# A change to a kernel

A Trainium2 kernel in raw Bass. Each change is traced through the code before it is run; then its result is given, and at the end why.

## The inputs

From the reference program:

~~~python
D_MODEL = 1024
BATCH = 1
SEQ = 256
DEPTH = 2
DEC_BATCH = 1
DEC_SEQ = 64
PAST_LEN = 512
CHUNK = 64
N_EVEN = (DEPTH + 1) // 2
N_ODD = DEPTH // 2
EPS = 1e-6
A_HEADS = 8
A_HEAD_DIM = 64
A_W = A_HEADS * A_HEAD_DIM
IDX_HEADS = 4
IDX_DIM = 64
TOPK_MAX = 256
Q_BLOCK = 64
N_BUCKETS = 32
MAX_DISTANCE = 128
B_HEADS = 4
B_KEY_DIM = 64
B_VAL_DIM = 128
B_KW = B_HEADS * B_KEY_DIM
B_VW = B_HEADS * B_VAL_DIM
B_GATE_RANK = 16
B_GATE_TAU = 16.0
C_HEADS = 8
C_HEAD_DIM = 128
C_W = C_HEADS * C_HEAD_DIM
CONV_WIDTH = 4
CONV_CH = 3 * C_W
D_FF = 2816
EVEN_SIZES = (A_W, A_W, A_W, IDX_HEADS * IDX_DIM, IDX_DIM, IDX_HEADS, B_KW, B_KW, B_VW, B_VW, B_GATE_RANK)
EVEN_IN = 3 * A_W + IDX_HEADS * IDX_DIM + IDX_DIM + IDX_HEADS + 2 * B_KW + 2 * B_VW + B_GATE_RANK
ODD_SIZES = (CONV_CH, C_W, C_HEADS, C_HEADS)
ODD_IN = CONV_CH + C_W + 2 * C_HEADS
kernel_name = 'streaming_dsa_gla_gdn_macaron_step'
~~~

The reference program's inputs, by name, type and shape:

~~~text
x_prompt: float32 [1, 256, 1024]
x_sample: float32 [1, 64, 1024]
cache_attn_k: float32 [1, 1, 512, 8, 64]
cache_attn_v: float32 [1, 1, 512, 8, 64]
cache_idx_k: float32 [1, 1, 512, 64]
state_gla: float32 [1, 1, 4, 64, 128]
state_delta: float32 [1, 1, 8, 128, 128]
state_conv: float32 [1, 1, 3, 3072]
ffn_norm: float32 [2, 2, 1024]
ffn_w_gate: float32 [2, 2, 1024, 2816]
ffn_w_up: float32 [2, 2, 1024, 2816]
ffn_w_down: float32 [2, 2, 2816, 1024]
mix_norm: float32 [2, 1024]
ev_w_in: float32 [1, 1024, 3412]
ev_q_norm: float32 [1, 64]
ev_k_norm: float32 [1, 64]
rel_bias: float32 [32, 8]
ev_gate_w2: float32 [1, 16, 256]
ev_gate_b2: float32 [1, 256]
ev_gla_norm: float32 [1, 128]
ev_w_out: float32 [1, 1024, 1024]
od_w_in: float32 [1, 1024, 4112]
od_conv_w: float32 [1, 4, 3072]
od_a_log: float32 [1, 8]
od_dt_bias: float32 [1, 8]
od_norm: float32 [1, 128]
od_w_out: float32 [1, 1024, 1024]
~~~

## The kernel

This version passes the check below. Parts that the changes do not touch are left out, as marked.

~~~python
from contextlib import ExitStack
import concourse.bass as bass
from concourse import mybir
ALU = mybir.AluOpType
ACT = mybir.ActivationFunctionType
F32 = mybir.dt.float32
F32R = mybir.dt.float32r
AX = mybir.AxisListType.X
P = 128
D = 1024
KT = D // P
TP, TS = 256, 64
T = TP + TS
ARENA_N = 52968
RB_N = 29300
CH = 64
NCH = T // CH
PAST = 512
FF = 2816
FT = FF // P
# ... lines 21 to 26 left out
IDX_H, IDX_D, IDX_PAIRS = 4, 64, 2
# ... lines 28 to 31 left out
C_H, C_D, C_PAIRS = 8, 128, 4
N_BUCKETS, MAX_DIST = 32, 128
REL0 = NK_S - 1
REL_N = 640
EV = {}
# ... lines 37 to 41 left out
EV_LOADS = [[(EV["qi"], 128), (EV["qi"] + 128, 128)], [(EV["ki"], 68), (EV["ab"], 16)]]
# ... lines 43 to 46 left out
N_EV = 2 * len(EV_LOADS)
OD_TILES = list(range(8, 16)) + list(range(0, 8)) + list(range(16, 32))
N_OD = len(OD_TILES)
GU_FFN = [0, 22 + 14, 22 + 14 + 22, 22 + 14 + 22 + 22 + 16]
GU_EV = 22
GU_OD = 80
# ... lines 53 to 57 left out
def bucket_runs():
    def bucket(rel):
        n, half = abs(rel), N_BUCKETS // 2
# ... lines 61 to 73 left out
def build(nc, I, O):
    with ExitStack() as ctx:
        def sb(name, shape):
            return ctx.enter_context(nc.sbuf_tensor(name, shape, F32))
        def sem(name):
            return ctx.enter_context(nc.semaphore(name))
# ... lines 80 to 83 left out
        def place(name, *dims):
            at = placed[0]
            n_ = 1
            for d in dims:
                n_ *= d
            placed[0] = at + (n_ + 7) // 8 * 8
            assert placed[0] <= ARENA_N
            return nc.alloc_sbuf_tensor_at(name, [P, *dims], F32, offset=arena_at + 4 * at), at
        def rounded(name, at, *dims):
            return nc.alloc_sbuf_tensor_at(name, [P, *dims], F32R, offset=arena_at + 4 * at)
# ... lines 94 to 100 stand in the diff
        ones, _ = place("ones", P)
        cols, _ = place("cols", 226)
        rs, _ = place("rs", 1280)
        oT = hT[:, :, :]
        h_hi = rounded("h_hi", hT_at, KT, T)
# ... lines 106 to 111 stand in the diff
        def banks(b, m, n):
            return PS[:, b * 512:(b + m) * 512].rearrange("p (a c) -> p a c", a=m)[:, :, 0:n]
        def view(t, at, *dims):
            n = 1
            for d in dims:
                n *= d
            flat = t[:, at:at + n]
            if len(dims) == 1:
                return flat
            names = "abcd"[:len(dims)]
            return flat.rearrange(f"p ({' '.join(names)}) -> p {' '.join(names)}",
                                  **{n_: d for n_, d in zip(names, dims)})
# ... lines 124 to 126 left out
        qbd = view(RA, 0, NCH, A_PAIRS, P)
        qibd = view(RA, 2560, NCH, IDX_PAIRS, P)
        pT = view(RA, 3840, 5, 512)
# ... lines 130 to 135 stand in the diff
        e_b = view(RA, 3840 + 1920, 2, T)
        dwi = view(RA, 6400, 10, CH)
        n = SPLIT_N
        rstd = view(RB, n, T); n += T
# ... lines 140 to 160 left out
        bd_at = n
# ... lines 162 to 165 left out
        kwtok = view(RB, n, 3, 68); n += 204
# ... lines 167 to 170 left out
        qm = view(RB, n, B_PAIRS, T); n += 640
# ... lines 172 to 177 stand in the diff
        ktok = view(RB, 0, 3, 512)
        rX3 = view(RB, l_at, 2, 256)
        rX2 = view(RB, l_at + 512, 2, 192)
        rYS = view(RB, l_at + 896, 2, NK_S)
        rY1 = view(RB, l_at + 2048, 2, 128)
# ... lines 183 to 190 left out
        Dm = view(RB, n, NCH, C_PAIRS, P); n += 2560
# ... lines 192 to 198 stand in the diff
        colG = view(RB, n, 2, NCH, C_PAIRS); n += 40
# ... lines 200 to 221 left out
        Rr = view(RA, 6144, C_PAIRS, P)
        S_odd = view(RA, 0, C_H, P)
        S_sample = view(RA, 1024, C_H, P)
# ... lines 225 to 232 stand in the diff
        gated = view(rs, 640, 2, T)
# ... lines 234 to 241 left out
        def growv(i):
            return rows8[:, i, :]
# ... lines 244 to 247 left out
        C_FFN, C_MIX, C_GLA, C_OD, C_B2, C_QN, C_KN = 0, 32, 48, 49, 50, 52, 53
        C_CONV, C_ST = 54, 150
        gu_loaded = [sem("gu_loaded0"), sem("gu_loaded1")]
        dn_loaded = [sem("dn_loaded0"), sem("dn_loaded1")]
        gu_half, gu_done = sem("gu_half"), sem("gu_done")
        dn_half, dn_done = sem("dn_half"), sem("dn_done")
# ... lines 254 to 260 stand in the diff
        params_in, x_in, caches_in, small_in, out_sem = (sem(s) for s in (
            "params_in", "x_in", "caches_in", "small_in", "out_sem"))
        pool_step, dve_step, act_step = sem("pool_step"), sem("dve_step"), sem("act_step")
        pro_pe, pro_evac = sem("pro_pe"), sem("pro_evac")
        scratch = nc.dram_tensor("bias_rows", (A_H, CH, REL_N), F32, kind="Internal").ap()
        def gu_source(n):
# ... lines 267 to 273 left out
            if GU_EV <= n < GU_EV + len(EV_LOADS):
                tiles = EV_LOADS[n - GU_EV]
# ... lines 276 to 297 left out
        def halves_before(f, c):
            return 2 * ((FT + KT) * f + c)
        def gu_free(n):
# ... lines 301 to 307 stand in the diff
                    return lo_done, halves_before(f, FT + n - DN_FFN[f] + 1)
            return dn_done, n + 1
        X_FFN = [0, 16, 24, 40]
# ... lines 311 to 321 stand in the diff
                 "vt_evac t1 u1_pe u1_evac bm y_pe y_evac t_pe u_pe t_upd u_upd cs_pe cs_evac eg qe ks_pe r_ready "
                 "vn_pe vn_evac o_pe s_pe s_upd osq osum orecip orstd osp zt og states ds_in gexp spread")
        o = {k: sem("od_" + k) for k in names.split()}
        block = ctx.enter_context(nc.Block())
        @block.sync
        def _(sp):
            def load_gu(n):
                if n >= 2:
                    sp.wait_ge(*gu_free(n - 2))
                for dst, src in gu_source(n):
                    sp.dma_start(dst, src).then_inc(gu_loaded[n % 2], 16)
# ... lines 333 to 360 left out
            sp.dma_start(kcn, I["cache_attn_k"][0, 0].rearrange("(t p) h d -> p t (h d)", p=P)).then_inc(caches_in, 16)
            sp.dma_start(vcache, I["cache_attn_v"][0, 0].rearrange("(t p) h d -> p t (h d)", p=P)).then_inc(caches_in, 16)
            sp.dma_start(ipn, I["cache_idx_k"][0, 0].rearrange("(t p) d -> p t d", p=P)).then_inc(caches_in, 16)
            sp.dma_start(Sg5,
                         I["state_gla"][0, 0].rearrange("(a b) d e -> a (b d) e", b=2).rearrange("a q e -> q a e")).then_inc(caches_in, 16)
            sp.dma_start(w2[0:B_RANK, :], I["ev_gate_w2"][0]).then_inc(caches_in, 16)
            ffn(0, GU_EV)
            for l in range(2, len(EV_LOADS)):
                load_gu(GU_EV + l)
            load_dn(DN_EV)
            load_dn(DN_EV + 1)
            load_gu(GU_FFN[1])
            load_gu(GU_FFN[1] + 1)
            load_dn(DN_EV + 2)
            load_dn(DN_EV + 3)
# ... lines 376 to 385 stand in the diff
            load_dn(DN_OD + 1)
            load_gu(GU_FFN[3])
            load_gu(GU_FFN[3] + 1)
            load_dn(DN_OD + 2)
            load_dn(DN_OD + 3)
            ffn(3, None)
        @block.tensor
        def _(pe):
            mm, tr = pe.matmul, pe.transpose
# ... lines 395 to 408 left out
            def norm(r):
                if r == 0:
                    pe.wait_ge(pro_evac, 7)
                    for k in range(KT):
                        if k % 2 == 0:
                            pe.wait_ge(sq_done, k // 2 + 1)
                        ins = mm(bank(6, T), ones[:, :], squares[:, k, :], start=(k == 0), stop=(k == KT - 1))
                else:
                    pe.wait_ge(total_ready, r)
                    ins = mm(bank(6, T), ones[:, :], total, start=True, stop=True)
                ins.then_inc(norm_sum, 1)
            def block_product(out, slot, at, hi, lo, first, last):
                w_hi, w_lo = w_parts[:, slot, 0, at:at + P], w_parts[:, slot, 1, at:at + P]
# ... lines 422 to 456 left out
            def project_out(base_dn, base_x):
                for m in range(KT):
# ... lines 459 to 461 left out
                    pe.wait_ge(x_upd, base_x + 1 + m)
                    for k in range(KT):
# ... lines 464 to 478 stand in the diff
                pe.wait_ge(caches_in, 16 * 5)
                for p in range(A_PAIRS):
                    for kt in range(4):
                        ins = tr(bank(p)[:, kt * P:(kt + 1) * P], kcn[:, kt, p * P:(p + 1) * P], ident[:, :])
                    ins.then_inc(s["kct_pe"], 1)
                for kt in range(4):
# ... lines 485 to 494 stand in the diff
                        raw_scores_x()
# ... lines 496 to 498 left out
                        raw_scores_y()
# ... lines 500 to 506 stand in the diff
                        gate()
# ... lines 508 to 511 left out
                pe.wait_ge(s["pv_evac"], 5)
                project_out(DN_EV, X_EV)
            def key_token_rows():
                pe.wait_ge(s["ev_evac"], T_KI + 1)
# ... lines 516 to 518 left out
                ins.then_inc(s["kw_pe"], 1)
            def raw_scores_x():
                pe.wait_ge(s["idx_prep"], 1)
                for b, bk in ((3, 4), (2, 5)):
# ... lines 523 to 552 stand in the diff
                    pe.wait_ge(squared, p + 1)
                    ins = mm(bank(4 + p, T), halves[:, :], sqE[:, p, :], start=True, stop=True)
                ins.then_inc(done, 1)
            def gate():
                pe.wait_ge(s["qk_recip"], 2)
                for j in range(2):
                    ins = mm(bank(4 + j, T), w2[0:B_RANK, j * P:(j + 1) * P], pr[0:B_RANK, T_AB, :], start=True, stop=True)
                ins.then_inc(s["gate_pe"], 1)
# ... lines 561 to 606 left out
            def attention():
# ... lines 608 to 669 left out
                scores(4)
# ... lines 671 to 685 stand in the diff
                        gate_rows(0)
# ... lines 687 to 699 left out
                value_rows((4,))
# ... lines 701 to 706 stand in the diff
                    for c in range(NCH):
                        at = (w * NCH + c) * 8
                        ins = tr(bank(6)[0:CH, at:at + 8], growv(2 + w)[0:C_H, c * CH:(c + 1) * CH], ident[0:C_H, 0:C_H])
# ... lines 710 to 821 left out
            def recurrence():
# ... lines 823 to 866 left out
                for t in range(24):
                    if t == 0:
                        pe.wait_ge(o["s_upd"], NCH)
                    b, at = (t // 4, t % 4) if t < 16 else (6 + (t - 16) // 4, t % 4)
# ... lines 871 to 894 left out
        def _(sc):
            act_ = sc.activation
            steps = [0]
            def link(ins):
                steps[0] += 1
                ins.then_inc(act_step, 1)
                sc.wait_ge(act_step, steps[0])
            def copy(out, in_, scale=1.0):
                return act_(out, in_, ACT.Copy, scale=scale)
# ... lines 904 to 930 left out
            def split_gate_up(f, slot, c, i):
# ... lines 932 to 945 left out
                for j in range(2):
                    copy(w_parts[:, slot, 0, j * 1024:(j + 1) * 1024], gu[:, slot, j * 1024:(j + 1) * 1024])\
                        .then_inc(hi_done, 1)
            def split_down(f, slot, m, i):
# ... lines 950 to 953 left out
                else:
                    sc.wait_ge(gu_done, GU_FFN[f] + FT - 1 + m)
# ... lines 956 to 961 stand in the diff
                    act_(tanh_g[:, slot, :], gated[:, slot, :], ACT.Tanh, scale=0.5).then_inc(tanh_done, 1)
                if f == 0:
                    sc.wait_ge(pro_evac, 7)
                    for j in range(4):
                        act_(squares[:, 2 * j:2 * j + 2, :], xT[:, 2 * j:2 * j + 2, :], ACT.Square).then_inc(sq_done, 1)
                sc.wait_ge(x_upd, x_base + 2)
                for k in range(KT):
                    copy(h_hi[:, k, :], xT[:, k, :], cols[:, gain + k:gain + k + 1]).then_inc(h_hi_done, 1)
# ... lines 970 to 982 left out
                    split_down(f, 1, 1, i)
# ... lines 984 to 989 stand in the diff
                sc.wait_ge(s["kct_pe"], 5)
# ... lines 991 to 999 stand in the diff
                            copy(dst, bank(t % 4, T).rearrange("p (c t) -> p c t", t=CH)).then_inc(s["ev_evac"], 1)
# ... lines 1001 to 1020 stand in the diff
                            act_(sqE[:, p, :], pr[:, T_K + p, :], ACT.Square).then_inc(s["ksq"], 1)
                        sc.wait_ge(s["qk_recip"], 1)
                        act_(rs[:, 0:4 * T], rs[:, 0:4 * T], ACT.Sqrt).then_inc(s["qk_rstd"], 1)
                    if l == 11:
                        sc.wait_ge(s["qk_recip"], 2)
                        act_(rs[:, 0:4 * T], rs[:, 0:4 * T], ACT.Sqrt).then_inc(s["qk_rstd"], 1)
                sc.wait_ge(s["g_neg"], 1)
# ... lines 1028 to 1079 left out
                turned(3)
                exps(4)
# ... lines 1082 to 1087 stand in the diff
                        if t >= 4:
                            sc.wait_ge(o["conv"], t - 3)
                        copy(qp[:, t % 4, 3:259], bank(t % 4, TP))
                        copy(qp[:, t % 4, 262:326], bank(t % 4)[:, TP:T]).then_inc(o["evac"], 1)
                    else:
                        copy(zT[:, t - 24, :], bank(t % 4, T)).then_inc(o["evac"], 1)
                def silu_tanh(t):
# ... lines 1095 to 1097 left out
                    act_(th2[:, t % 2, :], cring[:, t % 4, :], ACT.Tanh, scale=0.5).then_inc(o["th"], 1)
                def square(g):
# ... lines 1100 to 1102 left out
                    act_(sq4, group(g), ACT.Square).then_inc(o["sq"], 1)
# ... lines 1104 to 1117 stand in the diff
                        sc.wait_ge(o["cols_ready"], 1)
                        act_(egc, colG[:, 0, :, :], ACT.Exp).then_inc(o["gexp"], 1)
                    if t in (6, 8):
                        half = t // 2 - 3
                        sc.wait_ge(o["row_pe"], half + 1)
                        act_(expG[:, 4 * half:4 * half + 4, :], banks(4, 4, T), ACT.Exp).then_inc(o["eg"], 1)
# ... lines 1124 to 1190 left out
            def epilogue():
                for i in range(3):
                    n_ = P if i < 2 else TS
                    for half in range(2):
                        sc.wait_ge(pro_pe, 7 + 2 * i + half + 1)
# ... lines 1196 to 1200 left out
            even()
# ... lines 1202 to 1208 stand in the diff
            epilogue()
        @block.vector
        def _(ve):
            tt, ts, stt, cp = ve.tensor_tensor, ve.tensor_scalar, ve.scalar_tensor_tensor, ve.tensor_copy
            steps = [0]
            def link(ins):
                steps[0] += 1
                ins.then_inc(dve_step, 1)
                ve.wait_ge(dve_step, steps[0])
            def mean_square_recip(r):
                ve.wait_ge(norm_sum, r + 1)
# ... lines 1220 to 1230 stand in the diff
                    w = slice(j * raw.shape[2] // 2, (j + 1) * raw.shape[2] // 2)
                    ve.wait_ge(hi_done, halves_before(f, c) + 1 + j + 4 * i)
                    tt(w_parts[:, slot, 1, w], half, w_parts[:, slot, 0, w].bitcast(F32), ALU.subtract).then_inc(lo_done, 1)
            def ffn(f, gain):
                act_hi_32 = act_hi[:, :].bitcast(F32)
                mids = (2 * FT + KT) * f
                def activate(slot, c, i):
# ... lines 1238 to 1249 left out
                    cp(act_hi[:, cols_], gated[:, slot, :]).then_inc(act_mid, 1)
                    ve.wait_ge(act_mid, mids + 2 + 2 * c + 4 * i)
                    tt(act_lo[:, cols_], gated[:, slot, :], act_hi_32[:, cols_], ALU.subtract).then_inc(act_split, 1)
                def residual(slot, m, i):
                    ve.wait_ge(dn_done, DN_FFN[f] + 1 + m + 2 * i)
                    tt(tanh_g[:, slot, :], bank(4 + slot, T), rstd, ALU.mult).then_inc(act_mid, 1)
                    ve.wait_ge(act_mid, mids + 2 * FT + 1 + m + 2 * i)
                    xm = xf[:, m * T:(m + 1) * T] if type(i) is int else xf[:, bass.ds(2 * T * i + T * m, T)]
# ... lines 1258 to 1264 stand in the diff
                mean_square_recip(NORM_FFN[f])
                activate(0, 0, 0)
                with ve.Fori(0, FT // 2 - 1) as i:
# ... lines 1268 to 1283 left out
            def residual(base_dn):
                for m in range(KT):
                    ve.wait_ge((dn_half, dn_done)[m % 2], half_count(base_dn, m))
                    tt(xT[:, m, :], bank(4 + m % 2, T), xT[:, m, :], ALU.add).then_inc(x_upd, 1)
            def half_count(base_dn, m):
                if m % 2:
# ... lines 1290 to 1298 stand in the diff
                for par in range(2):
                    h = slice(par * IDX_D, (par + 1) * IDX_D)
# ... lines 1301 to 1303 left out
                ins.then_inc(s["idx_prep"], 1)
                ve.wait_ge(s["kw_pe"], 1)
# ... lines 1306 to 1315 left out
                tt(dwi, istk.unsqueeze(1).to_broadcast([P, 10, CH]),
                   wcol.rearrange("p c a -> p (c a)").unsqueeze(2).to_broadcast([P, 10, CH]), ALU.mult)\
                    .then_inc(s["dwi_ready"], 1)
# ... lines 1319 to 1322 left out
                def penalty(pen, work):
                    ts(pen[0:CH, :], work, TAKEN, -BIG, ALU.not_equal, ALU.mult)
# ... lines 1325 to 1342 stand in the diff
                    ve.wait_ge(summed, 1)
                    link(ts(view(rs, 0, 4, T), banks(4, 4, T), 1.0 / A_D, EPS, ALU.mult, ALU.add))
                    ve.reciprocal(rs[:, 0:4 * T], rs[:, 0:4 * T]).then_inc(s["qk_recip"], 1)
                left = TOP_S // 8 - TOP_P // 8
# ... lines 1347 to 1353 stand in the diff
                        ins = stt(qbd[h, :, p, par * CH:(par + 1) * CH],
                                  pr[h, T_Q + p, :].rearrange("p (c t) -> p c t", t=CH), cols[h, C_QN:C_QN + 1],
                                  rs[h, p * T:(p + 1) * T].rearrange("p (c t) -> p c t", t=CH), ALU.mult, ALU.mult)
                        ins.then_inc(s["q_ready"], 1)
                ve.wait_ge(s["q_ready"], 8)
# ... lines 1359 to 1379 left out
                tt(gdm.rearrange("p a (c t) -> p (a c) t", t=CH), g4, g4[:, :, CH // 2:CH // 2 + 1].to_broadcast([P, 10, CH]),
                   ALU.subtract)
# ... lines 1382 to 1388 stand in the diff
                    for p in range(B_PAIRS):
# ... lines 1390 to 1394 left out
                stt(qm, pr[:, T_QB:T_QB + 2, :], B_K ** -0.5, gdm, ALU.mult, ALU.mult).then_inc(s["bds_ready"], 1)
# ... lines 1396 to 1483 left out
            def odd():
                g = [growv(i)[0:C_H, :] for i in range(4)]
# ... lines 1486 to 1492 stand in the diff
                link(ts(g[3], g[3], 1.0, None, ALU.add))
# ... lines 1494 to 1500 left out
                def conv(t):
# ... lines 1502 to 1509 left out
                    for j in range(1, 4):
                        at = C_CONV + 24 * j + tile_
# ... lines 1512 to 1515 left out
                def silu(t):
                    ve.wait_ge(o["th"], t + 1)
                    part, h = OD_TILES[t] // 8, OD_TILES[t] % 8
# ... lines 1519 to 1660 left out
            ve.sem_inc(x_upd, 2)
            ve.sem_inc(act_done, 2)
            ve.sem_inc(act_split, 2)
            split(0, gu, 0, 0, 0)
            ffn(0, C_FFN)
# ... lines 1666 to 1672 stand in the diff
        def _(po):
            steps = [0]
            def link(ins):
                steps[0] += 1
                ins.then_inc(pool_step, 1)
                po.wait_ge(pool_step, steps[0])
            def store(dst, src):
                po.dma_start(dst, src).then_inc(out_sem, 16)
# ... lines 1681 to 1708 left out
            def squares_of(r, x_base):
                for k in range(KT):
                    po.wait_ge(x_upd, x_base - KT + k + 3)
# ... lines 1712 to 1714 left out
                    else:
                        ins = po.tensor_tensor(total, xT[:, k, :], xT[:, k, :], ALU.mult)
# ... lines 1717 to 1732 stand in the diff
                store(O[f"s_attn_{name}"][0, 0].rearrange("p h d -> p (h d)"), tok[0:TS, 2, :])
# ... lines 1734 to 1737 left out
            po.wait_ge(x_upd, X_FFN[1] + 2)
# ... lines 1739 to 1752 left out
            for i in range(6):
                m = 1 << i
                part = lev[:, i, :].rearrange("p (n r) -> p n r", r=2 * m)[:, :, 0:m]
# ... lines 1756 to 1761 left out
                    link(ins)
# ... lines 1763 to 1768 stand in the diff
                for c in range(NCH):
# ... lines 1770 to 1803 left out
    ins = {name: nc.dram_tensor(f"in_{name}", arrays[f"in_{name}"].shape, F32, kind="ExternalInput").ap()
           for name in INPUTS}
# ... lines 1806 to 1809 left out
~~~

## The check

Each version is built for the chip and then run in the instruction-level simulator with its race detector on. The run must end, and the outputs must be finite and agree with the reference within bounds. A version can fail by a data race, a semaphore race, a deadlock, NaN or inf, wrong values, a read of memory that it has not written, or a refusal by the build. The simulator fills memory that was never written with NaN and refuses most reads of bytes that still belong to an earlier tile.

## Change 1, to the kernel above

~~~diff
--- before.py
+++ after.py
@@ -94,7 +94,7 @@
         xT, _ = place("xT", KT, T)
         hT, hT_at = place("hT", KT, T)
         gu, _ = place("gu", 2, 2048)
-        dn, _ = place("dn", 2, FT * 128)
+        dn, dn_at = place("dn", 2, FT * 128)
         RA, RA_at = place("RA", 7040)
         RB, RB_at = place("RB", RB_N)
         ident, _ = place("ident", P)
@@ -106,6 +106,7 @@
         act_hi = rounded("act_hi", RA_at, FT * T)
         h_lo = rounded("h_lo", RB_at, KT, T)
         act_lo = rounded("act_lo", RB_at + KT * T, FT * T)
+        w_mix = rounded("w_mix", dn_at, 2, 2, KT * P)
         w_parts = rounded("w_parts", RB_at + (KT + FT) * T, 2, 2, FT * P)
         def bank(b, n=512, at=0):
             return PS[:, b * 512 + at:b * 512 + at + n]
@@ -130,6 +131,7 @@
         workX = view(RA, 3840, 256)
         workY = view(RA, 3840 + 256, 576)
         sqE = view(RA, 3840 + 1280, 4, T)
+        h32_even = view(RA, 3840, KT, T)
         gx = view(RA, 3840, 2, T)
         gx2 = view(RA, 3840 + 640, 2, T)
         e_mid_n = view(RA, 3840 + 1280, 2, T)
@@ -172,6 +174,7 @@
         pen3 = view(RB, n, 256); n += 256
         pen1 = view(RB, n, 128); n += 128
         assert n <= SPLIT_N, n
+        h_lo_even = rounded("h_lo_even", RB_at + bd_at, KT, T)
         vtok = view(RB, high_at + 2048, 3, 512)
         penS = view(RB, high_at + 2048 + 1536, NK_S)
         pen2 = view(RB, high_at + 2048 + 1536 + NK_S, 192)
@@ -192,7 +195,6 @@
         lev = view(RB, n, 6, P); n += 768
         maskI = view(RB, n, P); n += P
         maskS = view(RB, n, P); n += P
-        wab = view(RB, n, 8, 16); n += 128
         rows8 = view(RB, n, 4, T); n += 4 * T
         gl = view(RB, n, C_H, NCH); n += C_H * NCH
         es8 = view(RB, n, C_H, NCH); n += C_H * NCH
@@ -225,8 +227,11 @@
         sqO = view(RA, 2048, 512)
         zth = view(RA, 2560, 8, T)
         cring = view(RA, 0, 4, 323)
-        sq4 = view(RA, 2560, 4 * T)
-        th2 = view(RA, 3840, 2, 323)
+        sq4 = view(RA, 1292, 4 * T)
+        th2 = view(RA, 2572, 2, 323)
+        wab = view(RA, 3224, KT, 40)
+        h32_odd = view(RA, 0, KT, T)
+        h_lo_odd = rounded("h_lo_odd", RA_at + 4480, KT, T)
         vbx = pr[:, T_VB:T_VB + 4, :].rearrange("p a b -> p (a b)").rearrange("p (a c e) -> p a c e", a=2, e=P)
         ytok = view(RA, 0, 3, D)
         tanh_g = view(rs, 0, 2, T)
@@ -254,7 +259,8 @@
         x_upd = sem("x_upd")
         scaled, tanh_done, act_mid, act_done, act_split = (sem(s) for s in (
             "scaled", "tanh_done", "act_mid", "act_done", "act_split"))
-        hi_done, lo_done, h_hi_done = sem("hi_done"), sem("lo_done"), sem("h_hi_done")
+        hi_done, lo_done, h_hi_done, h_made = sem("hi_done"), sem("lo_done"), sem("h_hi_done"), sem("h_made")
+        mix_hi, mix_lo, mix_half = sem("mix_hi"), sem("mix_lo"), sem("mix_half")
         sq_done, total_ready, norm_sum, norm_recip, norm_rstd, h_ready = (sem(s) for s in (
             "sq_done", "total_ready", "norm_sum", "norm_recip", "norm_rstd", "h_ready"))
         consts = sem("consts")
@@ -301,7 +307,9 @@
             for f in range(4):
                 if GU_FFN[f] <= n < GU_FFN[f] + FT:
                     return lo_done, halves_before(f, n - GU_FFN[f] + 1)
-            return gu_done, n + 1
+            return mix_lo, mix_halves(n) + 4
+        def mix_halves(n):
+            return 4 * (n - GU_EV) if n < GU_OD else 2 * N_EV + 4 * (n - GU_OD)
         def dn_free(n):
             for f in range(4):
                 if DN_FFN[f] <= n < DN_FFN[f] + KT:
@@ -311,11 +319,11 @@
         X_EV, X_OD = 8, 32
         NORM_FFN = [0, 2, 3, 5]
         NORM_EV, NORM_OD = 1, 4
-        names = ("ev_evac kct_pe kct_evac kw_pe kw_evac idx_prep rawX rawX_used combX combX_used rawY rawY_used combY "
-                 "combY_used dwi_ready qsq ksq qsum ksum qk_recip qk_rstd q_ready k_ready gate_pe gate_used g_neg "
-                 "g_ln g_args g_exps bds_ready zero_q zero_bd ktr ktok_evac vtr vtok_evac ga_pe abd_ready vp_pe vp_evac "
+        names = ("ev_evac kct_pe kct_evac kw_pe kw_evac idx_prep raw raw_used comb "
+                 "comb_used dwi_ready qsq ksq qsum ksum qk_recip qk_rstd q_ready k_ready gate_pe gate_used g_neg "
+                 "g_ln g_args g_exps bds_ready zero ktr ktok_evac vtr vtok_evac ga_pe abd_ready vp_pe vp_evac "
                  "kl_pe kl_evac su_pe sg_ready go_pe go_evac gsq gsum grecip grstd sil_t ob_ready qk_pe l_done nmx "
-                 "exps_done p_ready pt_pe pt_evac pv_pe pv_evac bias_out bias_in zero_qi")
+                 "exps_done p_ready pt_pe pt_evac pv_pe pv_evac bias_out bias_in")
         s = {k: sem("ev_" + k) for k in names.split()}
         names = ("evac ab_in ab_pe conv th silu zero_v masks g1 g2 g_rows col_pe cols_ready row_pe "
                  "row_used dexp sq sum recip rstd kq_ready kk_pe kk_used kt_evac vt_pe "
@@ -376,10 +384,13 @@
             ffn(1, GU_FFN[2])
             sp.wait_ge(x_upd, X_FFN[1] + 2)
             sp.wait_ge(out_sem, 16 * 8)
-            sp.dma_start(wab, I["od_w_in"][0].rearrange("(k p) c -> p k c", p=P)[:, :, 4 * D:4 * D + 16])\
-              .then_inc(o["ab_in"], 16)
             sp.dma_start(Sd[:, 1, :, :], I["state_delta"][0, 0].rearrange("h d e -> d h e")).then_inc(o["ds_in"], 16)
             ffn(2, GU_OD)
+            sp.wait_ge(x_upd, X_OD + 2)
+            for j in range(2):
+                c0 = 4 * D + C_H * j
+                sp.dma_start(wab[:, :, 32 * j:32 * j + C_H],
+                             I["od_w_in"][0].rearrange("(k p) c -> p k c", p=P)[:, :, c0:c0 + C_H]).then_inc(o["ab_in"], 16)
             for l in range(2, 16):
                 load_gu(GU_OD + l)
             load_dn(DN_OD)
@@ -464,15 +475,22 @@
                         ins = mm(bank(4 + m % 2, T), dn[:, n % 2, k * 256 + (m % 2) * P:k * 256 + (m % 2) * P + P],
                                  oT[:, k, :], start=(k == 0), stop=(k == KT - 1))
                     ins.then_inc((dn_half, dn_done)[m % 2], 1)
-            def project_in(n, t, widths, evac):
-                pe.wait_ge(gu_loaded[n % 2], 32 * (n // 2 + 1))
+            def project_in(n, t, h_lo_, evac):
                 for j in range(2):
                     if t + j >= 4:
                         pe.wait_ge(evac, t + j - 3)
                     for k in range(KT):
-                        ins = mm(bank((t + j) % 4, T)[0:widths[j], :],
-                                 gu[:, n % 2, k * 256 + j * P:k * 256 + j * P + widths[j]], hT[:, k, :],
-                                 start=(k == 0), stop=(k == KT - 1))
+                        if k % 4 == 0:
+                            pe.wait_ge(mix_lo, mix_halves(n) + 2 * j + k // 4 + 1)
+                        if t + j == 0:
+                            pe.wait_ge(h_ready, KT * (NORM_EV if n < GU_OD else NORM_OD) + k + 1)
+                        w_hi, w_lo = (w_mix[:, j, part, k * P:(k + 1) * P] for part in range(2))
+                        out = bank((t + j) % 4, T)
+                        mm(out, w_hi, h_hi[:, k, :], start=(k == 0), stop=False)
+                        mm(out, w_hi, h_lo_[:, k, :], start=False, stop=False)
+                        ins = mm(out, w_lo, h_hi[:, k, :], start=False, stop=(k == KT - 1))
+                        if k == 3:
+                            ins.then_inc(mix_half, 1)
                     ins.then_inc((gu_half, gu_done)[j], 1)
             def even():
                 pe.wait_ge(x_upd, X_EV + 2)
@@ -485,10 +503,9 @@
                     ins = tr(bank(7)[0:IDX_D, kt * P:(kt + 1) * P], ipn[:, kt, :], ident[:, :])
                 ins.then_inc(s["kct_pe"], 1)
                 norm(NORM_EV)
-                pe.wait_ge(h_ready, KT * (NORM_EV + 1))
                 pe.wait_ge(s["kct_evac"], 5)
-                for l, tiles in enumerate(EV_LOADS):
-                    project_in(GU_EV + l, 2 * l, [w for _, w in tiles], s["ev_evac"])
+                for l in range(len(EV_LOADS)):
+                    project_in(GU_EV + l, 2 * l, h_lo_even, s["ev_evac"])
                     if l == 2:
                         key_token_rows()
                     if l == 4:
@@ -500,7 +517,7 @@
                     if l == 7:
                         combine_y()
                     if l == 8:
-                        head_sums(s["qsq"], s["combY_used"], 1, s["qsum"])
+                        head_sums(s["qsq"], s["comb_used"], 2, s["qsum"])
                     if l == 9:
                         head_sums(s["ksq"], s["qk_recip"], 1, s["ksum"])
                     if l == 10:
@@ -523,30 +540,30 @@
                     for p in range(IDX_PAIRS):
                         ins = mm(bank(bk)[:, p * 256:p * 256 + CH * (b + 1)], qibd[:, b, p, :], kiT[:, 0:CH * (b + 1)],
                                  start=True, stop=True)
-                ins.then_inc(s["rawX"], 1)
+                ins.then_inc(s["raw"], 1)
             def weigh(b, out, rrow, done=None):
                 for p in range(IDX_PAIRS):
                     ins = mm(out, dwi[:, 2 * b + p, :], rrow(p), start=(p == 0), stop=(p == 1))
                 if done is not None:
                     ins.then_inc(done, 1)
             def combine_x():
-                pe.wait_ge(s["rawX_used"], 1)
+                pe.wait_ge(s["raw_used"], 1)
                 pe.wait_ge(s["dwi_ready"], 1)
                 weigh(3, bank(7)[CH:P, 0:256], lambda p: rX3[:, p, :])
-                weigh(2, bank(7)[0:CH, 0:192], lambda p: rX2[:, p, :], s["combX"])
+                weigh(2, bank(7)[0:CH, 0:192], lambda p: rX2[:, p, :], s["comb"])
             def raw_scores_y():
                 for p in range(IDX_PAIRS):
                     mm(bank(4)[:, p * 128:(p + 1) * 128], qibd[:, 1, p, :], kiT[:, 0:128], start=True, stop=True)
                     mm(bank(5 + p), qibd[:, 4, p, :], kiT[:, TP:TP + 512], start=True, stop=True)
                     ins = mm(bank(4)[:, 256 + 64 * p:320 + 64 * p], qibd[:, 4, p, :], kiT[:, TP + 512:TP + NK_S],
                              start=True, stop=True)
-                ins.then_inc(s["rawY"], 1)
+                ins.then_inc(s["raw"], 1)
             def combine_y():
-                pe.wait_ge(s["rawY_used"], 1)
-                pe.wait_ge(s["combX_used"], 1)
+                pe.wait_ge(s["raw_used"], 2)
+                pe.wait_ge(s["comb_used"], 1)
                 weigh(4, bank(7)[CH:P, :], lambda p: rYS[:, p, 0:512])
                 weigh(4, bank(4)[CH:P, 0:64], lambda p: rYS[:, p, 512:NK_S])
-                weigh(1, bank(4)[0:CH, 128:256], lambda p: rY1[:, p, :], s["combY"])
+                weigh(1, bank(4)[0:CH, 128:256], lambda p: rY1[:, p, :], s["comb"])
             def head_sums(squared, free, n_free, done):
                 pe.wait_ge(free, n_free)
                 for p in range(4):
@@ -671,15 +688,10 @@
                 turn(4)
                 values(4)
             def odd():
-                pe.wait_ge(h_ready, KT * (NORM_OD + 1))
-                pe.wait_ge(o["ab_in"], 16)
-                for j in range(2):
-                    for k in range(KT):
-                        ins = mm(bank(4 + j, T)[0:C_H, :], wab[:, k, 8 * j:8 * j + 8], hT[:, k, :],
-                                 start=(k == 0), stop=(k == KT - 1))
-                ins.then_inc(o["ab_pe"], 1)
                 for l in range(16):
-                    project_in(GU_OD + l, 2 * l, [P, P], o["evac"])
+                    project_in(GU_OD + l, 2 * l, h_lo_odd, o["evac"])
+                    if l == 0:
+                        gates()
                     if l == 1:
                         gate_columns()
                     if l == 2:
@@ -701,6 +713,13 @@
                 recurrence()
                 pe.wait_ge(o["og"], NCH)
                 project_out(DN_OD, X_OD)
+            def gates():
+                pe.wait_ge(o["ab_in"], 32)
+                for k in range(KT):
+                    for part, h in ((0, h_hi), (1, h_lo_odd)):
+                        ins = mm(bank(4, T)[0:40, :], wab[:, k, :], h[:, k, :].bitcast(F32),
+                                 start=(k + part == 0), stop=(k == KT - 1 and part == 1))
+                ins.then_inc(o["ab_pe"], 1)
             def gate_columns():
                 pe.wait_ge(o["g_rows"], 1)
                 for w in range(2):
@@ -956,6 +975,23 @@
                 for j in range(2):
                     w = slice(j * FT * P // 2, (j + 1) * FT * P // 2)
                     copy(w_parts[:, slot, 0, w], dn[:, slot, w]).then_inc(hi_done, 1)
+            def split_mix(n, t):
+                j = t % 2
+                sc.wait_ge(gu_loaded[n % 2], 32 * (n // 2 + 1))
+                if t < 2:
+                    sc.wait_ge(lo_done, halves_before(1 if n < GU_OD else 3, 0))
+                raw = gu[:, n % 2, :].rearrange("p (k c) -> p k c", k=KT)[:, :, j * P:(j + 1) * P]
+                for half in range(2):
+                    if t >= 2 and half == 0:
+                        sc.wait_ge(mix_half, t - 1 + (0 if n < GU_OD else N_EV))
+                    elif t >= 2:
+                        sc.wait_ge((gu_half, gu_done)[j], n)
+                    copy(w_mix[:, j, 0, half * 512:(half + 1) * 512].rearrange("p (k c) -> p k c", k=4),
+                         raw[:, 4 * half:4 * half + 4, :]).then_inc(mix_hi, 1)
+            def h_high(r, h32):
+                for k in range(KT):
+                    sc.wait_ge(h_made, KT * (r // 3) + k + 1)
+                    copy(h_hi[:, k, :], h32[:, k, :]).then_inc(h_hi_done, 1)
             def ffn(f, gain, x_base):
                 def tanh(slot, c, i):
                     sc.wait_ge(scaled, FT * f + 1 + c + 2 * i)
@@ -984,6 +1020,8 @@
                 if f == 1:
                     split_gate_up(2, 0, 0, 0)
             def even():
+                split_mix(GU_EV, 0)
+                split_mix(GU_EV, 1)
                 for p in range(A_PAIRS):
                     sc.wait_ge(s["kct_pe"], p + 1)
                     copy(kcT[:, p, :], bank(p)).then_inc(s["kct_evac"], 1)
@@ -991,9 +1029,12 @@
                 copy(kiT[0:IDX_D, TP:TP + PAST], bank(7)[0:IDX_D, :])
                 copy(kiT[IDX_D:P, TP:TP + PAST], bank(7)[0:IDX_D, :]).then_inc(s["kct_evac"], 1)
                 root(NORM_EV)
+                h_high(NORM_EV, h32_even)
                 for l, tiles in enumerate(EV_LOADS):
                     for j, done in ((0, gu_half), (1, gu_done)):
                         t, w = 2 * l + j, tiles[j][1]
+                        if t + 2 < N_EV:
+                            split_mix(GU_EV + l + 1, t + 2)
                         sc.wait_ge(done, GU_EV + l + 1)
                         if T_VB <= t < T_VB + 4:
                             dst = vbx[:, (t - T_VB) // 2, :, (t % 2) * CH:(t % 2 + 1) * CH]
@@ -1001,20 +1042,20 @@
                         else:
                             copy(pr[0:w, t, :], bank(t % 4, T)[0:w, :]).then_inc(s["ev_evac"], 1)
                     if l == 4:
-                        sc.wait_ge(s["rawX"], 1)
+                        sc.wait_ge(s["raw"], 1)
                         act_(rX3, bank(4).rearrange("p (a c) -> p a c", a=2), ACT.Relu)
                         act_(rX2, bank(5).rearrange("p (a c) -> p a c", a=2)[:, :, 0:192], ACT.Relu)\
-                            .then_inc(s["rawX_used"], 1)
+                            .then_inc(s["raw_used"], 1)
                     if l == 5:
                         for p in range(4):
                             sc.wait_ge(s["ev_evac"], T_Q + p + 1)
                             act_(sqE[:, p, :], pr[:, T_Q + p, :], ACT.Square).then_inc(s["qsq"], 1)
                     if l == 6:
-                        sc.wait_ge(s["rawY"], 1)
+                        sc.wait_ge(s["raw"], 2)
                         for p in range(IDX_PAIRS):
                             act_(rYS[:, p, 0:512], bank(5 + p), ACT.Relu)
                             act_(rYS[:, p, 512:NK_S], bank(4)[:, 256 + 64 * p:320 + 64 * p], ACT.Relu)
-                        act_(rY1, bank(4, 256).rearrange("p (a c) -> p a c", a=2), ACT.Relu).then_inc(s["rawY_used"], 1)
+                        act_(rY1, bank(4, 256).rearrange("p (a c) -> p a c", a=2), ACT.Relu).then_inc(s["raw_used"], 1)
                     if l == 9:
                         sc.wait_ge(s["qsum"], 1)
                         for p in range(4):
@@ -1082,6 +1123,8 @@
                 turned(4)
             def odd():
                 def tile_out(t):
+                    if t + 2 < N_OD:
+                        split_mix(GU_OD + t // 2 + 1, t + 2)
                     done = (gu_half, gu_done)[t % 2]
                     sc.wait_ge(done, GU_OD + t // 2 + 1)
                     if t < 24:
@@ -1104,14 +1147,17 @@
                 def root(g):
                     sc.wait_ge(o["recip"], g + 1)
                     act_(hcol[:, g, :], hcol[:, g, :], ACT.Sqrt).then_inc(o["rstd"], 1)
-                sc.wait_ge(small_in, 48)
-                act_(cols[0:C_H, 224:225], cols[0:C_H, 222:223], ACT.Exp)
-                sc.wait_ge(o["g1"], 1)
-                act_(growv(3)[0:C_H, :], growv(3)[0:C_H, :], ACT.Exp)
-                link(act_(growv(1)[0:C_H, :], growv(1)[0:C_H, :], ACT.Exp))
-                act_(growv(1)[0:C_H, :], growv(1)[0:C_H, :], ACT.Ln, bias=1.0).then_inc(o["g2"], 1)
+                def gates():
+                    sc.wait_ge(small_in, 48)
+                    act_(cols[0:C_H, 224:225], cols[0:C_H, 222:223], ACT.Exp)
+                    sc.wait_ge(o["g1"], 1)
+                    act_(growv(3)[0:C_H, :], growv(3)[0:C_H, :], ACT.Exp)
+                    link(act_(growv(1)[0:C_H, :], growv(1)[0:C_H, :], ACT.Exp))
+                    act_(growv(1)[0:C_H, :], growv(1)[0:C_H, :], ACT.Ln, bias=1.0).then_inc(o["g2"], 1)
                 for t in range(N_OD):
                     tile_out(t)
+                    if t == 1:
+                        gates()
                     if t and t <= 24:
                         silu_tanh(t - 1)
                     if t == 3:
@@ -1202,7 +1248,10 @@
             split_gate_up(1, 0, 0, 0)
             ffn(1, C_FFN + 8, X_FFN[1])
             ffn(2, C_FFN + 16, X_FFN[2])
+            split_mix(GU_OD, 0)
+            split_mix(GU_OD, 1)
             root(NORM_OD)
+            h_high(NORM_OD, h32_odd)
             odd()
             split_gate_up(3, 0, 0, 0)
             ffn(3, C_FFN + 24, X_FFN[3])
@@ -1220,11 +1269,16 @@
                 link(ts(rstd, bank(6, T), 1.0 / D, EPS, ALU.mult, ALU.add))
                 ve.reciprocal(rstd, rstd).then_inc(norm_recip, 1)
                 ve.wait_ge(norm_rstd, r + 1)
-            def norm(r, gain):
+            def norm(r, gain, h32, h_lo_):
                 mean_square_recip(r)
-                for k in range(KT):
-                    stt(hT[:, k, :], xT[:, k, :], cols[:, gain + k:gain + k + 1], rstd, ALU.mult, ALU.mult)\
-                        .then_inc(h_ready, 1)
+                for k in range(KT + 1):
+                    if k < KT:
+                        stt(h32[:, k, :], xT[:, k, :], cols[:, gain + k:gain + k + 1], rstd, ALU.mult, ALU.mult)\
+                            .then_inc(h_made, 1)
+                    if k:
+                        ve.wait_ge(h_hi_done, KT * r + k)
+                        tt(h_lo_[:, k - 1, :], h32[:, k - 1, :], h_hi[:, k - 1, :].bitcast(F32), ALU.subtract)\
+                            .then_inc(h_ready, 1)
             def split(f, raw, slot, c, i):
                 for j in range(2):
                     half = raw[:, slot, j * raw.shape[2] // 2:(j + 1) * raw.shape[2] // 2]
@@ -1258,7 +1312,7 @@
                     stt(xm, tanh_g[:, slot, :], 0.25, xm, ALU.mult, ALU.add).then_inc(x_upd, 1)
                 xf = xT[:, :, :].rearrange("p k t -> p (k t)")
                 for k in range(KT):
-                    ve.wait_ge(h_hi_done, KT * f + k + 1)
+                    ve.wait_ge(h_hi_done, KT * NORM_FFN[f] + k + 1)
                     stt(h_lo[:, k, :], xT[:, k, :], cols[:, gain + k:gain + k + 1], h_hi[:, k, :].bitcast(F32),
                         ALU.mult, ALU.subtract).then_inc(h_ready, 1)
                 split(f, gu, 1, 1, 0)
@@ -1290,9 +1344,9 @@
                     return base_dn + m // 2 + 1
                 return (4 if base_dn == DN_OD else 0) + m // 2 + 1
             def even():
-                norm(1, C_MIX)
+                norm(NORM_EV, C_MIX, h32_even, h_lo_even)
                 ve.wait_ge(s["ev_evac"], 3)
-                ve.wait_ge(s["zero_qi"], 1)
+                ve.wait_ge(s["zero"], 1)
                 for h in (slice(0, IDX_D), slice(IDX_D, P)):
                     cp(kiT[h, 0:TP], pr[0:IDX_D, T_KI, 0:TP])
                     cp(kiT[h, TP + PAST:TP + NK_S], pr[0:IDX_D, T_KI, TP:T])
@@ -1325,18 +1379,18 @@
                     return ts(pen[CH:P, :], work, TAKEN, -BIG, ALU.not_equal, ALU.mult)
                 ve.memset(workX[0:CH, 192:256], PADDED)
                 ve.memset(workY[0:CH, 128:NK_S], PADDED)
-                ve.wait_ge(s["combX"], 1)
+                ve.wait_ge(s["comb"], 1)
                 cp(workX[CH:P, :], bank(7)[CH:P, 0:256])
-                cp(workX[0:CH, 0:192], bank(7)[0:CH, 0:192]).then_inc(s["combX_used"], 1)
-                ve.wait_ge(s["combX_used"], 1)
+                cp(workX[0:CH, 0:192], bank(7)[0:CH, 0:192]).then_inc(s["comb_used"], 1)
+                ve.wait_ge(s["comb_used"], 1)
                 take8(workX, TOP_P // 8)
                 penalty(pen3, workX[CH:P, :])
                 penalty(pen2, workX[0:CH, 0:192])
-                ve.wait_ge(s["combY"], 1)
+                ve.wait_ge(s["comb"], 2)
                 cp(workY[CH:P, 0:512], bank(7)[CH:P, :])
                 cp(workY[CH:P, 512:NK_S], bank(4)[CH:P, 0:64])
-                cp(workY[0:CH, 0:128], bank(4)[0:CH, 128:256]).then_inc(s["combY_used"], 1)
-                ve.wait_ge(s["combY_used"], 1)
+                cp(workY[0:CH, 0:128], bank(4)[0:CH, 128:256]).then_inc(s["comb_used"], 1)
+                ve.wait_ge(s["comb_used"], 2)
                 take8(workY, TOP_P // 8)
                 penalty(pen1, workY[0:CH, 0:128])
                 def head_rstd(summed, n_):
@@ -1347,7 +1401,7 @@
                 head_rstd(s["qsum"], 1)
                 take8(workY, left // 2)
                 ve.wait_ge(s["qk_rstd"], 1)
-                ve.wait_ge(s["zero_q"], 1)
+                ve.wait_ge(s["zero"], 2)
                 for p in range(A_PAIRS):
                     for par in range(2):
                         h = slice(par * A_D, (par + 1) * A_D)
@@ -1382,7 +1436,7 @@
                 tt(gdl.rearrange("p a (c t) -> p (a c) t", t=CH), g4[:, :, CH - 1:CH].to_broadcast([P, 10, CH]), g4,
                    ALU.subtract).then_inc(s["g_args"], 1)
                 ve.wait_ge(s["g_exps"], 1)
-                ve.wait_ge(s["zero_bd"], 1)
+                ve.wait_ge(s["zero"], 3)
                 for par in range(2):
                     h = slice(par * B_K, (par + 1) * B_K)
                     w = slice(par * CH, (par + 1) * CH)
@@ -1486,7 +1540,7 @@
                 link(ve.memset(qp[:, :, 0:3], 0.0))
                 ve.wait_ge(small_in, 48)
                 ve.wait_ge(o["ab_pe"], 1)
-                ts(g[3], bank(5, T)[0:C_H, :], -80.0, -1.0, ALU.max, ALU.mult)
+                ts(g[3], bank(4, T)[32:32 + C_H, :], -80.0, -1.0, ALU.max, ALU.mult)
                 link(ts(g[0], bank(4, T)[0:C_H, :], cols[0:C_H, 223:224], None, ALU.add))
                 stt(g[1], g[0], -1.0, g[0], ALU.mult, ALU.min).then_inc(o["g1"], 1)
                 ve.wait_ge(o["g2"], 1)
@@ -1666,7 +1720,7 @@
             even()
             ffn(1, C_FFN + 8)
             ffn(2, C_FFN + 16)
-            norm(NORM_OD, C_MIX + 8)
+            norm(NORM_OD, C_MIX + 8, h32_odd, h_lo_odd)
             odd()
             ffn(3, C_FFN + 24)
         @block.gpsimd
@@ -1717,16 +1771,28 @@
                     if k < KT - 1:
                         link(ins)
                 ins.then_inc(total_ready, 1)
+            def split_mix(n, t):
+                j = t % 2
+                raw = gu[:, n % 2, :].rearrange("p (k c) -> p k c", k=KT)[:, :, j * P:(j + 1) * P]
+                for half in range(2):
+                    w = slice(half * 512, (half + 1) * 512)
+                    po.wait_ge(mix_hi, mix_halves(n) + 2 * j + half + 1)
+                    po.tensor_tensor(w_mix[:, j, 1, w].rearrange("p (k c) -> p k c", k=4),
+                                     raw[:, 4 * half:4 * half + 4, :],
+                                     w_mix[:, j, 0, w].bitcast(F32).rearrange("p (k c) -> p k c", k=4),
+                                     ALU.subtract).then_inc(mix_lo, 1)
             squares_of(NORM_EV, X_EV)
-            po.wait_ge(x_upd, X_EV + 2)
-            po.wait_ge(h_ready, KT * (NORM_EV + 1))
-            po.memset(view(RA, 2560, 1280), 0.0).then_inc(s["zero_qi"], 1)
-            po.memset(view(RA, 0, 2560), 0.0).then_inc(s["zero_q"], 1)
-            po.wait_ge(s["kct_pe"], 4)
-            po.memset(view(RB, bd_at, 3840), 0.0).then_inc(s["zero_bd"], 1)
-            po.wait_ge(s["kw_evac"], 1)
-            store(O["p_idx_k"][0, 0].rearrange("(i p) d -> p i d", p=P), kwtok[:, 0:2, 0:IDX_D])
-            store(O["s_idx_k"][0, 0], kwtok[0:TS, 2, 0:IDX_D])
+            for t in range(N_EV):
+                split_mix(GU_EV + t // 2, t)
+                if t == 1:
+                    po.memset(view(RA, 2560, 1280), 0.0).then_inc(s["zero"], 1)
+                    po.memset(view(RA, 0, 2560), 0.0).then_inc(s["zero"], 1)
+                if t == 12:
+                    po.wait_ge(s["kw_evac"], 1)
+                    store(O["p_idx_k"][0, 0].rearrange("(i p) d -> p i d", p=P), kwtok[:, 0:2, 0:IDX_D])
+                    store(O["s_idx_k"][0, 0], kwtok[0:TS, 2, 0:IDX_D])
+            po.wait_ge(gu_done, GU_EV + len(EV_LOADS))
+            po.memset(view(RB, bd_at, 3840), 0.0).then_inc(s["zero"], 1)
             for name, tok in (("v", vtok), ("k", ktok)):
                 po.wait_ge(s[name + "tok_evac"], 3)
                 store(O[f"p_attn_{name}"][0, 0].rearrange("(i p) h d -> p i (h d)", p=P), tok[:, 0:2, :])
@@ -1763,6 +1829,9 @@
             ins.then_inc(o["masks"], 1)
             squares_of(NORM_FFN[2], X_FFN[2])
             squares_of(NORM_OD, X_OD)
+            for t in range(N_OD):
+                split_mix(GU_OD + t // 2, t)
+            po.wait_ge(gu_done, GU_OD + 16)
             po.memset(vnew.rearrange("p a b e -> p (a b e)"), 0.0).then_inc(o["zero_v"], 1)
             po.sem_inc(o["states"], 1)
             for level in range(5):
~~~

### Trace

1. Hunks in order.
 - `dn_at` is exposed. `w_mix` is a F32R view [2, 2, 1024] at `dn_at`.
 - `h32_even` goes at RA 3840, `h_lo_even` at RB `bd_at`.
 - `wab` leaves RB for RA 3224 as [8, 40]. `sq4` and `th2` move, and `h32_odd` and `h_lo_odd` appear.
 - New semaphores are `h_made`, `mix_hi`, `mix_lo`, `mix_half`. `gu_free` for mix loads becomes `mix_lo`.
 - `rawX`/`rawY`, `combX`/`combY` and `zero_*` merge.
 - SP loads `wab` in two DMAs after `ffn(2, GU_OD)`.
 - PE `project_in` runs three rounded products per k. The odd gate product moves after l = 0 and goes into bank 4 rows 0:40.
 - ACT gets `split_mix` (high part) and `h_high`. DVE `norm` makes h32 and the low part. Pool gets `split_mix` (low part), and its memsets move.

2. Counts of h. For `NORM_EV` = 1, `h_high` waits `h_made` from 8*(1//3)+1 = 1. For `NORM_OD` = 4 it starts at 9. `h_hi_done` is cumulative per norm: ffn 0 gives 8, even reaches 16, ffn 1 24, ffn 2 32, odd 40, ffn 3 48. DVE waits `KT * r + k` with k from 1, and the ffn wait is now `KT * NORM_FFN[f] + k + 1`, giving 1, 17, 25, 41 at k = 0. These agree.

3. Is the mix pipeline free of a cycle? The `EV_LOADS` span is GU_FFN[1] - GU_EV = 36 - 22 = 14 loads, 28 tiles. `mix_halves(22)` = 0, and 4 per load follow. Tile t = 2 (n = 23) waits `mix_half` ≥ 1, which tile 0 gives at k = 3, then `gu_half` ≥ 23, which tile 0 of load 22 gives at its end. Tile 27 (n = 35) waits `mix_half` ≥ 26 and `gu_done` ≥ 35; tile 25 supplies both. The odd phase adds `N_EV` = 28 and `mix_halves(80)` = 56, consistent. ACT issues the split of t + 2 before evacuating t, and PE needs the evacuation of t only at tile t + 4. No cycle.

4. Is `gu` read only after it is written? ACT waits `gu_loaded[n % 2]` ≥ 32*(n//2+1). Pool waits `mix_hi`, which follows that wait. Narrow tiles (68 and 16 columns) now read all 128 columns; the rest holds finite weights of the earlier FFN loads. `load_gu(n)` waits `mix_lo` ≥ `mix_halves(n-2) + 4`, and the low split is the last reader of that slot, since PE no longer reads `gu`. Closed.

5. Does `w_mix` start after the FFN has left `dn`? `split_mix` for t < 2 waits `lo_done` ≥ halves_before(1, 0) = 60, so ffn 0 has split every down slot. The odd phase waits halves_before(3, 0) = 180, likewise. That end holds.

6. Does `w_mix` finish before `dn` is reloaded? `w_mix` covers floats 0..4095 of `dn`. Slot 0 of `dn` is floats 0..2815, slot 1 is 2816..5631. On SP the order is
 `for l in range(2, len(EV_LOADS)): load_gu(GU_EV + l)` and then `load_dn(DN_EV)`, `load_dn(DN_EV + 1)`.
 The last `load_gu`, n = 35, waits for load 33: `mix_lo` ≥ 4*11 + 4 = 48. The dn load's slot wait comes from `dn_free(DN_EV - 2)`. With ffn 0's eight dn loads ahead, that index is in FFN 0 and returns `lo_done, halves_before(f, FT + n - DN_FFN[f] + 1)`, i.e. 2*(22+7) = 58. That count is reached before the mix phase begins.

7. What is still live in `w_mix` at `mix_lo` = 48? Loads 34 and 35, tiles 24 to 27, are not yet split low. ACT must write `w_mix[:, j, 0, ...]`, Pool `w_mix[:, j, 1, w]`, and PE reads both. Projection weights are read at `k * 256 + (m % 2) * P` up to k = 7, so a mix dn load fills 2048 floats. In slot 0 that is floats 0..2047, exactly `w_mix[:, 0, :, :]`. In slot 1 it is 2816..4863, which covers most of `w_mix[:, 1, 1]` and part of `w_mix[:, 1, 0]`. SP has no printed wait on `gu_done`, `gu_half` or a final `mix_lo` in front of these DMAs. Before the change `dn` was idle in the mix phase, so no such wait was needed.

8. Could a left-out line order it? The body of `load_dn` is not printed, but it is not touched by the diff, and the printed slot-release rule points to `lo_done`. Issuing on the sync queue orders nothing against PE, ACT or Pool: the Trainium skill (Architecture, "The Big Picture") states that engines run in parallel and synchronise only through semaphores. So the DMA write is unordered with the PE reads and ACT/Pool writes of tiles 24 to 27. The finding stands.

9. Same place in the odd phase: after `for l in range(2, 16)` SP goes to `load_dn(DN_OD)`, whose predecessor slot belongs to ffn 2, with tiles 28 to 31 still to run. It repeats the overlap.

10. The moved `wab`: floats 3224..3543 of RA, once `act_hi`. SP waits `x_upd` ≥ 34, all of ffn 2's residuals, so its PE readers are done. `h32_odd` ends at 2560, `th2` at 3218, `h_lo_odd` starts at 4480; none meets it. Columns 8..31 are not loaded but hold finite `act_hi` data, and output rows 8..31 are not read. DVE reads bank 4 at partitions 32:40, a quadrant start, and `ab_in` ≥ 32 covers both DMAs.

11. Merged semaphores: `raw` 1 and 2 both come from PE and `comb` 1 and 2 also from PE. `raw_used` comes from ACT alone, `comb_used` from DVE. `zero` comes from Pool: 1 for qibd, 2 for qbd, 3 for the RB memset behind `gu_done` ≥ 36, so `h_lo_even` is finished with. The memsets at t = 1 follow `squares_of`, whose last wait is `x_upd` ≥ 10, so `act_hi` of ffn 0 is free. In-order thresholds match.

12. `zth` (RA 2560..5119) and `Rr` (6144..) overlap `h_lo_odd`; their writers are left out, so nothing is claimed there.

13. Weighing: the counts, the gate product and the merged semaphores close. The `dn` alias does not. The projection weights' DMA into `dn` has only conditions that are true before tiles 24 to 27 use the same bytes, and this holds on every schedule. Wrong values could follow, but the race detector should report the unordered access first. A data race is forecast in the even phase.

Verdict before the run: it fails with a data race (chance of passing: 6 in 100).

### Result

The version failed with a data race.

~~~text
RaceCondition: Single-core race (core 0)
READ(w_mix_63) without proper synchronization with prior op WRITE(dn_52) that updates dn_loaded0 to 80, but this READ only waited on dn_loaded0 >= 64. The prior op is SDMA packets on HWDGE queue of SP (qSPDynamicHW) engines 0,1,2,3,4,5,6,7,8,9,10,11,12,13,14,15 (#87 on engine 0).
Prior Instruction I-176 :  SP DMACopy wait:S[lo_done]>=58 out=[dt.float32@dn_52_set:[[5632, 128], [256, 8], [1, 256]]] in=[dt.float32@in_ev_w_out_set:[[1024, 128], [131072, 8], [1, 256]]] queue=qSPDynamicHW mode=Copy oob_is_err=True cce_op=AluOpType.bypass single_packet=False ant_dge_precooked=True  update:S[dn_loaded0]+=16
Current Instruction I-1699 :  PE Matmult wait:S[mix_lo]>=45 out=[dt.float32@PS_set+1024:[[4096, 128], [1, 320]]] in=[dt.float32r@h_hi_59_set:[[2560, 128], [1, 320]], dt.float32r@w_mix_63_set:[[4096, 128], [1, 128]]] start_tensor_calc=True stop_tensor_calc=False tile_size=(128, 128) tile_position=(0, 0) 
~~~

## Trying a fix

Steps 6 to 9 found this: I-176, passing `lo_done` at 58, writes `dn` while PE's I-1699 still reads `w_mix` for load 33 (`mix_lo` 45). A repair can put PE's last mix product before the first projection load, in both the even and odd phases.

~~~diff
--- before.py
+++ after.py
@@ -376,4 +376,5 @@
             for l in range(2, len(EV_LOADS)):
                 load_gu(GU_EV + l)
+            sp.wait_ge(gu_done, GU_EV + len(EV_LOADS))
             load_dn(DN_EV)
             load_dn(DN_EV + 1)
@@ -394,4 +395,5 @@
             for l in range(2, 16):
                 load_gu(GU_OD + l)
+            sp.wait_ge(gu_done, GU_OD + 16)
             load_dn(DN_OD)
             load_dn(DN_OD + 1)
~~~

PE raises `gu_done` to 36 and 96 only after its last mix tile, whose `mix_lo` waits also cover the ACT and Pool writes. All mix loads are already issued, so SP's waits should close no cycle. The main risk is a second fault in the odd phase, where left-out writers of `zth` or `Rr` may meet `h_lo_odd`; the run never got that far. A pass is still the likelier end. Chance of passing: 83 in 100.

The patched version read memory that it had not written, or went out of bounds.

~~~text
RuntimeError: Attempt to read data for sbuf tensor RA_53 (id: 11) accessed memory that's potentially conflicting with
  - act_hi_60 (line 93, 
~~~

### A second try, on top of the first

The `dn` race no longer shows; another fault it hid does. The message, cut after "line 93,", says a read through `RA_53` met bytes still belonging to `act_hi_60`. `gates()` likely makes that read: it takes `wab[:, k, :]`, all 40 columns. The change widened `wab` from 16 to 40 and placed it at RA 3224..3543, but its DMAs fill only columns 0..7 and 32..39. Columns 8..31 keep ffn 2's `act_hi`; step 10 accepted them as finite, but the check refuses most reads of bytes of an earlier tile. As long as the product reads all 40 columns, a repair must write them all before the read. Ending both source slices at the same columns and widening the second to 32, from 4*D - 16 to 4*D + 16, fills 8..39 and leaves the gate columns, destinations' disjointness and `ab_in` count unchanged.

~~~diff
--- before.py
+++ after.py
@@ -390,7 +390,8 @@
             sp.wait_ge(x_upd, X_OD + 2)
             for j in range(2):
-                c0 = 4 * D + C_H * j
-                sp.dma_start(wab[:, :, 32 * j:32 * j + C_H],
-                             I["od_w_in"][0].rearrange("(k p) c -> p k c", p=P)[:, :, c0:c0 + C_H]).then_inc(o["ab_in"], 16)
+                w0, w1 = ((0, C_H), (C_H, 32 + C_H))[j]
+                c1 = 4 * D + C_H * (j + 1)
+                sp.dma_start(wab[:, :, w0:w1],
+                             I["od_w_in"][0].rearrange("(k p) c -> p k c", p=P)[:, :, c1 - (w1 - w0):c1]).then_inc(o["ab_in"], 16)
             for l in range(2, 16):
                 load_gu(GU_OD + l)
~~~

All 320 floats of `wab` are now DMA data, and both DMAs still raise `ab_in` to 32 before `gates()`. The slice ends at 4*D + 16, the width of the input; rows 8..31 of bank 4 take finite sums that no printed line reads. The remaining risk lies later in the odd phase, in left-out uses of `zth`, `Rr` or the merged ranges, and in another partly written view of RA. It weighs less than the closed fault. Chance of passing: 80 in 100.

The patched version passed the check.

The run confirms the waits and the filled `wab` together; the odd wait was not tested alone, and the version was not run on a chip. The two added waits cure the alias. The wider `wab` load only meets the check's rule: it replaces finite bytes in columns 8 to 31, whose sums go to rows 8 to 31 of bank 4, and no printed line reads those rows. The waits give up overlap: `load_gu(GU_FFN[1])` and `load_gu(GU_FFN[3])`, each with the load after it, need only `mix_lo` but now also wait for PE's last mix product. The reader of `wab` was inferred, and the pass bears it out.

## Why change 1 failed

The case turns on the rule that engines are ordered only by semaphores, from the Trainium skill (Architecture, "The Big Picture"). In the passing kernel PE read `gu` directly and `dn` had no reader in this phase, so `lo_done` was enough. Matmuls complete in program order, so the last `gu_done` covers every PE read of `w_mix`, and those reads follow the splits. A chip could overwrite weights in use (not run).

The second fault has another rule: the check refuses most reads of bytes that still belong to an earlier tile, even where the values are finite and no result of them is used. The matmul reads all 40 columns of `wab`, so each must have been written through `RA`, the tensor of which `wab` is a view, after `act_hi` last wrote there. Before the change `wab` was [8, 16] in RB, filled whole by one DMA, and each product read eight loaded columns.

The trace in hindsight. The forecast was right for the first fault. Steps 6 to 8 decided it.

Step 7 is false in "most of `w_mix[:, 1, 1]`": floats 3072 to 4095 lie wholly inside 2816 to 4863, so all of it is covered. Step 8's "of tiles 24 to 27" starts too late: `mix_lo` = 48 shows tiles 22 and 23 split, not read, and the message's read belongs to tile 22. Step 7's list of what is still live and step 13 leave out the same two tiles. Step 9's "tiles 28 to 31" likewise leaves out 26 and 27.

Step 8 rested partly on the unprinted `load_dn` body; the printed `wait:S[lo_done]>=58` settles it. The odd-phase race of step 9 was never shown by a run; the patched version waits there too.

Step 10 saw the unloaded `wab` columns and passed them because they are finite and their output rows unused. That judges the values, not the check's rule on earlier tiles, so step 13's claim that "the gate product" closes is false.

To carry over. When a new view is laid over a weight buffer, check that every later write into that buffer, a DMA's included, is ordered after the view's last reader. A count that only shows the view was written does not free it. Check too that every byte the view's readers name, used or not, was last written through the tensor of which the view is a view.
